# A change to a kernel

A Trainium2 kernel in Tile. Each change is traced through the code before it is run; then its result is given, and at the end why.

## The inputs

From the reference program:

~~~python
D_MODEL = 2048
BATCH = 1
SEQ = 128
DEPTH = 1
DEC_BATCH = 1
DEC_SEQ = 256
PAST_LEN = 128
GRID_W = 64
HEAD_DIM = 128
W_A = D_MODEL // 4
W_B = D_MODEL // 4
W_C = D_MODEL // 4
W_D = D_MODEL // 4
N_HEADS_A = W_A // HEAD_DIM
N_HEADS_B = W_B // HEAD_DIM
N_GROUPS_D = 4
GROUP_D = W_D // N_GROUPS_D
POOL_WINDOWS = (2, 4, 8, 16)
CHUNK_A = 64
CHUNK_B = 128
CONV_W = 3
D_FF = 5632
EPS = 1e-6
SPLIT_SIZES = (W_A,) * 5 + (W_B,) * 2 + (W_C,) * 3 + (W_D,)
D_IN = sum(SPLIT_SIZES)
SPLIT_POINTS = [int(v) for v in np.cumsum(SPLIT_SIZES)[:-1]]
kernel_name = 'hymba_style_diffusion_hgrn2_sgu_conv_pool_step'
_first_inputs = setup_inputs
_narrow_inputs = setup_inputs
~~~

The reference program's inputs, by name, type and shape:

~~~text
x_prompt: float32 [1, 128, 2048]
x_sample: float32 [1, 256, 2048]
c: float32 [1, 2048]
state_hgrn: float32 [1, 1, 2, 4, 128, 128]
c_ctx: float32 [2048]
w_ada: float32 [1, 2048, 12288]
b_ada: float32 [1, 12288]
norm_mix: float32 [1, 2048]
norm_ffn: float32 [1, 2048]
w_in: float32 [1, 2048, 5632]
lb_logits: float32 [1, 2, 512]
hgrn_norm: float32 [1, 512]
sgu_norm: float32 [1, 512]
w_sgu: float32 [1, 4, 128, 128]
b_sgu: float32 [1, 4, 128]
w_conv_c: float32 [1, 3, 512]
w_pool: float32 [1, 4, 128, 128]
pool_scale: float32 [1, 512]
w_out: float32 [1, 2048, 2048]
w_up: float32 [1, 2048, 11264]
w_conv_ffn: float32 [1, 3, 11264]
w_down: float32 [1, 5632, 2048]
norm_final: float32 [2048]
~~~

## The kernel

This version passes the check below. Parts that the changes do not touch are left out, as marked.

~~~python
import numpy as np
import concourse.bass as bass
import concourse.tile as tile
from concourse import mybir
from concourse._compat import with_exitstack
F32 = mybir.dt.float32
F32R = mybir.dt.float32r
U8 = mybir.dt.uint8
AF = mybir.ActivationFunctionType
ALU = mybir.AluOpType
PSUM = bass.MemoryType.PSUM
P = 128
D = 2048
KD = D // P
T = 384
TP = 128
TS = 256
NG = 3
D_FF = 5632
GRID_W = 64
EPS = 1e-6
RANGES = ((0, TP, 0), (TP, T, 1))
WINDOWS = (2, 4, 8, 16)
LEVELS = (1, 2, 4, 8, 16, 32, 64)
PAD = 8
PW = PAD + TP + 2 * PAD + TS + PAD
OFF = (PAD, PAD + TP + 2 * PAD)
W_V, W_GBV, W_U, W_DX, W_CC, W_CH, W_CB, W_H0 = range(8)
N_WIN = 11
ROUNDS = ((0, 2), (2, 6), (6, 16))
ADA_PE = ((3, (0, 1)), (2, (1,)), (4, (0,)))
ADA_LAST = (4, (1,))
ADA_DVE = ((2, (0, 1)), (5, (0, 1, 2, 3)))
START = (((0,),), ((1,), (2,)), ((3, 4), (5, 6), (7,)))
START_DVE = ()
PARTS = ((0, 16), (16, 14), (30, 14))
SMALLS = (
    ("c", 32), ("norm_mix", 16), ("norm_ffn", 16), ("norm_final", 16), ("b_ada", 96),
    ("hgrn_norm", 4), ("sgu_norm", 4), ("pool_scale", 4), ("lb", 8),
    ("wcc", 12), ("wcf", 264),
)
T_DMA = 1.46
TABLES = (AF.Silu, AF.Sigmoid, AF.Gelu_apprx_tanh, AF.Exp, AF.Sqrt)
T_MM = 0.165
T_MM512 = 0.218
class Engine:
    def __init__(self, eng, pipe, key, fixed, slow, fast, quick):
        self._e, self._p, self._k = eng, pipe, key
        self._f, self._s, self._q, self._quick = fixed, slow, fast, quick
    table = None
    def __getattr__(self, name):
        f = getattr(self._e, name)
# ... lines 53 to 55 left out
        def call(*args, **kw):
# ... lines 57 to 61 left out
            if name == "activation":
                cost += 0.09 * any(not isinstance(kw.get(x, 0.0), float) for x in ("scale", "bias"))
                func = kw.get("func", args[2])
                if func in TABLES and func != self.table:
                    self.table, cost = func, cost + 1.28
            self._p.book(self._k, cost)
            return f(*args, **kw)
        return call
class Pipe:
    def __init__(self, nc, pools, look_dma, look_split, backlog):
        self.nc = nc
        self.V = Engine(nc.vector, self, "d", 0.075, 1.04e-3, 0.52e-3, ("tensor_copy", "tensor_scalar"))
        self.S = Engine(nc.scalar, self, "a", 0.1, 0.83e-3, 0.83e-3, ())
        self.pools = pools
        self.LD, self.LS = look_dma, look_split
        self.backlog = backlog
        self.chunks = []
        self.threads = []
        self.now = 0.0
        self.clock = {"d": 0.0, "a": 0.0, "q": 12.0}
        self.end = 0.0
    def add(self, **chunk):
        self.chunks.append(chunk)
    def book(self, key, cost):
        self.clock[key] = max(self.clock[key], self.now) + cost
        self.end = max(self.end, self.clock[key])
    def dma(self, c):
        raw = self.pools["raw" if c.get("spare") is None else "spare"].tile([P, 1024], F32, tag="raw", name="raw")
        self.nc.sync.dma_start(raw, c["src"])
        c["raw"] = raw
        self.clock["q"] = max(self.clock["q"], self.now) + T_DMA
        c["there"] = self.clock["q"] + 2.0
    def split(self, c):
        if not c.get("split", True):
            return 0
        def gen():
            c["hi"] = self.pools["hi"].tile([P, 1024], F32R, tag="hi", name="whi")
            c["lo"] = self.pools["lo"].tile([P, 1024], F32R, tag="lo", name="wlo")
            self.S.copy(c["hi"], c["raw"])
            yield
            self.V.tensor_sub(c["lo"], c["raw"], c["hi"].bitcast(F32))
        c["gen"] = gen()
        self.threads.insert(sum(t[0] in self.splits for t in self.threads), [c["gen"], c["there"]])
        self.splits.append(c["gen"])
        return 1
    splits = []
    hold = True
    def spawn(self, gen, delay=0.0):
        self.threads.append([gen, self.clock[delay] + 0.1 if isinstance(delay, str) else self.now + delay])
    def start(self, gen):
        self.spawn(gen)
        self.step(self.threads[-1])
    def step(self, th):
        self.end = self.now
        try:
            wait = next(th[0])
        except StopIteration:
            self.threads.remove(th)
            if th[0] in self.splits:
                self.splits.remove(th[0])
            return False
        th[1] = self.clock[wait] + 0.1 if isinstance(wait, str) else max(self.end, self.now) + (wait or 0.1)
        return True
    def run_threads(self):
        for th in list(self.threads):
            own = th[0] in self.splits
            if own and self.hold:
                continue
            while th in self.threads and th[1] <= self.now and (own or max(self.clock["d"], self.clock["a"]) - self.now < self.backlog):
                self.step(th)
    def finish(self, gen=None):
        while True:
            left = [th for th in self.threads if gen is None or th[0] is gen]
            if not left:
                return
            for th in left:
                while self.step(th):
                    pass
    def run(self):
        n = len(self.chunks)
        nxt, ahead, loaded = 0, 0, 0
        for i in range(-1, n):
            while loaded < n:
                first = self.chunks[loaded].get("spare")
                if first is not None and i < first:
                    break
                if first is None and sum(c.get("spare") is None for c in self.chunks[i + 1:loaded]) >= self.LD:
                    break
                self.dma(self.chunks[loaded])
                loaded += 1
            while nxt < loaded and ahead < self.LS + (i >= 0):
                ahead += self.split(self.chunks[nxt])
                nxt += 1
# ... lines 155 to 162 left out
                self.run_threads()
            if c.get("gen"):
                self.finish(c["gen"])
            for cost in c["mm"](c):
                self.now += cost
                self.run_threads()
            self.chunks[i] = c = {"spare": c.get("spare")}
@with_exitstack
def trunk(ctx, tc, a, o):
    nc = tc.nc
    const = ctx.enter_context(tc.tile_pool(name="const", bufs=1))
    wp = ctx.enter_context(tc.tile_pool(name="wp", bufs=1))
    sp = ctx.enter_context(tc.tile_pool(name="sp", bufs=20))
    hp = ctx.enter_context(tc.tile_pool(name="hp", bufs=1))
    tmp = ctx.enter_context(tc.tile_pool(name="tmp", bufs=2))
    psa = ctx.enter_context(tc.tile_pool(name="psa", bufs=5, space=PSUM))
    psm = ctx.enter_context(tc.tile_pool(name="psm", bufs=3, space=PSUM))
    class WPool:
        def __init__(self, bufs):
            self.bufs = bufs
        def tile(self, *args, **kw):
            return wp.tile(*args, bufs=self.bufs, **kw)
    class Spare:
        def tile(self, shape, dtype, tag, name):
            return sp.tile(shape, dtype, tag="s", name=name)
    pipe = Pipe(nc, {"spare": Spare(), "raw": WPool(5), "hi": WPool(3), "lo": WPool(3)}, 5, 2, 2.5)
    V, S, G, PE, SY = pipe.V, pipe.S, nc.gpsimd, nc.tensor, nc.sync
    def slot(name, dtype=F32, shape=(P, 4, T)):
        return sp.tile(list(shape), dtype, tag="s", name=name)
    def row_tile(name):
        return tmp.tile([P, T], F32, name=name, tag="t", bufs=3)
    def wide(name):
        return hp.tile([P, 512], F32, name=name, tag="v2", bufs=4)
    def pair(name):
        return hp.tile([P, 2, T], F32, name=name, tag="kq", bufs=6)
    def acc(name):
        return psa.tile([P, 512], F32, tag="acc", name=name)
    def misc(name):
        return psm.tile([P, 512], F32, tag="m", name=name)
    def pe(cost, out, *args, **kw):
        PE.matmul(out, *args, **kw)
        pipe.now += cost
    n_small = sum(n for _, n in SMALLS)
    x = [slot(f"x{i}") for i in range(4)]
    sm = const.tile([P, n_small], F32, name="sm")
    posr = const.tile([P, 32], F32, name="posr")
    pos = wide("pos")
    misc_c = const.tile([P, 2 * P], F32, name="misc_c")
    def load_x(i, t, q):
        q.dma_start(t, a["xT"][i * 512:(i + 1) * 512].rearrange("(k p) t -> p k t", p=P))
    load_x(0, x[0], SY)
    SY.dma_start(posr, a["pos_r"].rearrange("p k c -> p (k c)"))
    SY.dma_start(sm, a["smalls"])
    S.dma_start(misc_c, a["misc"])
    load_x(1, x[1], SY)
    S.dma_start(pos, a["pos_c"].rearrange("p k c -> p (k c)"))
    load_x(2, x[2], SY)
    load_x(3, x[3], SY)
    ident = misc_c[:, 0:P]
    ones = misc_c[:, P:2 * P]
    one1 = misc_c[:, P:P + 1]
    at, off = {}, 0
    for name, n in SMALLS:
        at[name] = sm[:, off:off + n]
        off += n
    cvec = at["c"].rearrange("p (k v) -> p k v", v=2)
    b_ada = at["b_ada"].rearrange("p (i k) -> p i k", k=KD)
    wcc = at["wcc"].rearrange("p (m w) -> p m w", w=3)
    wcf = at["wcf"].rearrange("p (m w) -> p m w", w=3)
    eps = const.tile([P, 1], F32, name="eps")
    G.memset(eps, EPS)
    mhalf = const.tile([P, 4], F32, name="mhalf")
    G.memset(mhalf, -0.5)
    masks = const.tile([P, 8, P], U8, name="masks")
    mix = {}
    sqacc = const.tile([P, T], F32, name="sqacc")
    mods = const.tile([P, 6, KD, 2], F32, name="mods")
    def late_constants():
        for i in range(2):
            m = wide("mload")
            G.dma_start(m, a["masks"][:, 512 * i:512 * (i + 1)])
            V.tensor_copy(masks[:, 4 * i:4 * i + 4].rearrange("p l t -> p (l t)"), m)
    def mixer_weights():
        t = slot("mixw", shape=(P, 12, P))
        mix["wsT"], mix["wpl"], mix["bsg"] = t[:, 0:4], t[:, 4:8], t[:, 8:12]
        G.dma_start(mix["wsT"], a["w_sguT"].rearrange("h s p -> s h p"))
        G.dma_start(mix["wpl"], a["w_pool"].rearrange("g i o -> i g o"))
        G.dma_start(mix["bsg"], a["b_sgu"].rearrange("(o n) -> o n", o=1).to_broadcast([P, 512]).rearrange("q (h p) -> q h p", h=4))
    def mixer_state():
        mix["st0"] = slot("st0", shape=(P, 8, P))
        G.dma_start(mix["st0"], a["state"].rearrange("d h k v -> k (d h) v"))
    lb8 = at["lb"]
    lbt = const.tile([P, 4, 8], F32, name="lbt")
# ... lines 256 to 260 left out
    lb = lbt[:, 0]
    V.tensor_sub(lb, lbt[:, 2], lbt[:, 2])
    omlb = lbt[:, 1]
    V.tensor_scalar(out=omlb, in0=lb, scalar1=-1.0, scalar2=1.0, op0=ALU.mult, op1=ALU.add)
    pick = const.tile([P, 64], F32, name="pick")
    G.memset(pick, 0.0)
    G.memset(pick[:, 31:32], 1.0)
    svp = const.tile([P, 64], F32, name="svp")
# ... lines 269 to 271 left out
    def mean_square_rows(ps, sq):
        for g in range(NG):
            pe(0.21, ps[:, g:g + 1], sq[:, g * P:(g + 1) * P], one1, start=True, stop=True)
    def rstd_of(ps, n, count, name):
        r = tmp.tile([P, n], F32, name=f"{name}_r")
        V.tensor_scalar(out=r, in0=ps[:, 0:n], scalar1=1.0 / count, scalar2=EPS, op0=ALU.mult, op1=ALU.add)
        q = tmp.tile([P, n], F32, name=f"{name}_q")
        G.tensor_tensor(out=q, in0=r, in1=mhalf[:, 0:n], op=ALU.pow)
        return q
    def diags(q):
        out = []
        for g in range(NG):
            dg = tmp.tile([P, P], F32, name="dg", bufs=3)
            V.tensor_scalar(out=dg, in0=ident, scalar1=q[:, g:g + 1], scalar2=None, op0=ALU.mult)
            out.append(dg)
        return out
    def broadcast_rows(dst, dgs):
        for g in range(NG):
            pe(0.22, dst[:, g * P:(g + 1) * P], ones, dgs[g], start=True, stop=True)
    bc1 = tmp.tile([P, T], F32, name="bc1", bufs=1)
    def add_pos(xt, i, pos, posr):
        lat = xt[:, :, TP:T].rearrange("p k (r c) -> p k r c", c=GRID_W)
        if i < 2:
            add = posr[:, 16 * i:16 * i + 16].rearrange("p (k c) -> p k c", c=4).unsqueeze(3).to_broadcast([P, 4, 4, GRID_W])
        else:
            add = pos[:, 256 * (i - 2):256 * (i - 1)].rearrange("p (k c) -> p k c", c=GRID_W).unsqueeze(2).to_broadcast([P, 4, 4, GRID_W])
        for k in range(4):
            V.tensor_add(lat[:, k], lat[:, k], add[:, k])
    n1 = {}
    def input_squares(i):
        add_pos(x[i], i, pos, posr)
        n1[i] = slot("sq0")
        S.activation(n1[i], x[i], AF.Square)
    def input_pairs(i):
        V.tensor_add(n1[i][:, 0:2], n1[i][:, 0:2], n1[i][:, 2:4])
    def input_sums(i):
        if i == 0:
            n1["ps"] = misc("ps_n1")
        for k in range(2):
            PE.matmul(n1["ps"][:, 0:T], ones, n1[i][:, k], start=i == 0 and k == 0, stop=i == 3 and k == 1)
    def input_norm():
        v1 = row_tile("v1")
        S.activation(v1, n1["ps"][:, 0:T], AF.Sqrt, bias=eps, scale=1.0 / D)
        V.reciprocal(bc1, v1)
    def columns(ps, n, place):
        tr = tmp.tile([P, 8, 32], F32, name="tr")
        V.transpose(tr[:, 0:n].rearrange("p j c -> p (j c)"), ps[:, 0:32 * n])
        j0 = 0
        for i, k0, m in place:
            dst = mods[:, i, k0:k0 + m]
            V.tensor_add(dst, tr[:, j0:j0 + m, 0:2], b_ada[:, i, k0:k0 + m].unsqueeze(2).to_broadcast([P, m, 2]))
            if i in (1, 4):
                nm = at["norm_mix" if i == 1 else "norm_ffn"][:, k0:k0 + m]
                V.scalar_tensor_tensor(out=dst, in0=dst, scalar=1.0, in1=nm.unsqueeze(2).to_broadcast([P, m, 2]), op0=ALU.add, op1=ALU.mult)
            j0 += m
    ada_ps = {}
    def ada_pe(src, key, k0, nk, place, then=None):
        w = 256 // nk
        def mm(c):
            if k0 == 0:
                ada_ps[key] = misc("ps_ada")
            ps = ada_ps[key]
            raw = c["raw"].rearrange("p (k s n) -> p k s n", k=nk, s=4)
            for k in range(k0, k0 + nk):
                for s in range(4):
                    PE.matmul(ps[32 * s:32 * s + 32, 0:w], svp[:, 2 * k:2 * k + 32], raw[:, k - k0, s], start=k == 0, stop=k == KD - 1, tile_position=(0, 32 * s))
                yield 0.07 + w * 0.00167
            if k0 + nk == KD:
                def later():
                    columns(ada_ps.pop(key), w // 32, place)
                    yield
                    if then:
                        then()
                pipe.spawn(later(), 0.2)
        return dict(src=src, mm=mm, split=False)
    def ada_mod_pe(i, halves=(0, 1)):
        return [ada_pe(a["w_ada_pe"][i - 2, h, k], (i, h), k, 1, [(i, 8 * h, 8)]) for h in halves for k in range(KD)]
    ada_acc, pending = {}, []
    def ada_dve(src, key, k2, place, then=None):
        def mm(c):
            raw = c["raw"].rearrange("p (k n) -> p k n", k=2)
            if k2 == 0:
                while len(pending) > 1:
                    pipe.finish(pending.pop(0))
                ada_acc[key] = [wide("aacc0"), wide("aacc1")]
            t = ada_acc[key]
            for kk in range(2):
                k = 2 * k2 + kk
                for v in range(2):
                    if k == 0:
                        V.tensor_scalar(out=t[v], in0=raw[:, kk], scalar1=sv[:, k, v:v + 1], scalar2=None, op0=ALU.mult)
                    else:
                        V.scalar_tensor_tensor(out=t[v], in0=raw[:, kk], scalar=sv[:, k, v:v + 1], in1=t[v], op0=ALU.mult, op1=ALU.add)
            if k2 == 7:
                def later():
                    ps = misc("ps_mod")
                    for v in range(2):
                        for s in range(4):
                            PE.matmul(ps[32 * s:32 * s + 32, 0:P], pick[:, 31 - v:63 - v], t[v][:, s * P:(s + 1) * P], start=v == 0, stop=v == 1, tile_position=(0, 32 * s))
                    pipe.now += 0.56
                    yield 0.4
                    columns(ps, 4, place)
                    yield
                    if then:
                        then()
                pending.append(later())
                pipe.spawn(pending[-1], "d")
            yield 0.0
        return dict(src=src, mm=mm, split=False)
    def ada_mod_dve(i, q4s):
        return [ada_dve(a["w_ada_dve"][i - 2, q4, k2], (i, q4), k2, [(i, 4 * q4, 4)]) for q4 in q4s for k2 in range(8)]
    def mm_a(out, wh, wl, xh, xl, first, last):
        PE.matmul(out, wh, xh, start=first, stop=False)
        PE.matmul(out, wh, xl, start=False, stop=False)
        PE.matmul(out, wl, xh, start=False, stop=last)
    def mm_b(out, xh, xl, wh, wl, first, last):
        PE.matmul(out, xh, wh, start=first, stop=False)
        PE.matmul(out, xh, wl, start=False, stop=False)
        PE.matmul(out, xl, wh, start=False, stop=last)
    def split_affine(src, hi, lo, A, B, bc):
        t = row_tile("ht")
        V.tensor_mul(t, src, bc)
        yield
        for t0, t1, v in RANGES:
            S.activation(t[:, t0:t1], t[:, t0:t1], AF.Identity, scale=A[:, v:v + 1], bias=B[:, v:v + 1])
        S.copy(hi, t)
        yield
        V.tensor_sub(lo, t, hi.bitcast(F32))
    def split_into(hi, lo, src):
        S.copy(hi, src)
        V.tensor_sub(lo, src, hi.bitcast(F32))
    hh, hl = [None] * 4, [None] * 4
    def h_slots(i, name):
        hh[i] = slot(f"{name}h{i}", F32R)
        hl[i] = slot(f"{name}l{i}", F32R)
    h_done, h_queue, h_workers = set(), [], []
    def h_worker():
        while h_queue:
            yield from h_make(h_queue.pop(0))
        h_workers.pop()
    def h_make(j):
        if j % 4 == 0:
            h_slots(j // 4, "h")
        yield from split_affine(x[j // 4][:, j % 4], hh[j // 4][:, j % 4], hl[j // 4][:, j % 4], mods[:, 1, j], mods[:, 0, j], bc1)
        h_done.add(j)
    z = {}
    yh, yl = [None] * 4, [None] * 4
    ya = []
    def y_slots(i):
        yh[i] = slot(f"yh{i}", F32R)
        yl[i] = slot(f"yl{i}", F32R)
    def need_h(n):
        while not all(k in h_done for k in range(n)):
            for th in list(pipe.threads):
                if th[0] not in pipe.splits:
                    pipe.step(th)
                    if pipe.hold:
                        break
    def win_group(grp, rnd, evac):
        k_lo, k_hi = ROUNDS[rnd]
        token_major = grp in (W_V, W_GBV)
        n_acc, width = (NG, 512) if token_major else (4, T)
        accs = []
        out = []
        for k0 in range(k_lo, k_hi, 2):
            def pre(k0=k0):
                if rnd < 2 or grp == 0:
                    need_h(k0 + (1 if pipe.hold else 2))
                if rnd == 2 and k0 == k_lo:
                    if grp == 0:
                        mixer_weights()
                    if grp == W_CC:
                        late_constants()
                    if grp == W_CB:
                        mixer_state()
            def mm(c, k0=k0):
                if k0 == k_lo:
                    accs.extend(acc(f"acc{m}") for m in range(n_acc))
                    if rnd == 0:
                        z[grp] = slot(f"z{grp}", shape=(P, n_acc, width))
                hi = c["hi"].rearrange("p (k n) -> p k n", k=2)
                lo = c["lo"].rearrange("p (k n) -> p k n", k=2)
                order = [(m, kk) for m in range(n_acc) for kk in range(2)]
                if pipe.hold:
                    pipe.hold = False
                    order.sort(key=lambda t: t[1])
                for m, kk in order:
                    w = slice(m * P, (m + 1) * P)
                    k = k0 + kk
                    need_h(k + 1)
                    xh, xl = hh[k // 4][:, k % 4], hl[k // 4][:, k % 4]
                    if token_major:
                        mm_b(accs[m], xh[:, w], xl[:, w], hi[:, kk], lo[:, kk], k == k_lo, k == k_hi - 1)
                        yield 3 * T_MM512
                    else:
                        mm_a(accs[m][:, 0:T], hi[:, kk, w], lo[:, kk, w], xh, xl, k == k_lo, k == k_hi - 1)
                        yield 3 * T_MM
                    if k == k_hi - 1:
                        evac(z[grp], m, accs[m][:, 0:width])
            out.append(dict(src=a["w_in"][grp, k0 // 2], mm=mm, pre=pre))
        return out
    def ev_first(zt, m, t):
        S.copy(zt[:, m], t)
    def ev_add(zt, m, t):
        V.tensor_add(zt[:, m], t, zt[:, m])
    def ev_gbv(zt, m, t):
        ev_add(zt, m, t)
        S.activation(zt[:, m], zt[:, m], AF.Gelu_apprx_tanh)
        if m == NG - 1:
            ms = tmp.tile([P, 4], F32, name="ms")
            for g in range(NG):
                S.activation(wide("junk"), zt[:, g], AF.Square, accum_out=ms[:, g:g + 1])
            q = rstd_of(ms, NG, 512, "sg")
            for g in range(NG):
                S.activation(zt[:, g], zt[:, g], AF.Copy, scale=q[:, g:g + 1])
    def ev_u(zt, m, t):
        ev_add(zt, m, t)
        S.activation(zt[:, m], zt[:, m], AF.Gelu_apprx_tanh)
        if m == 3:
            pipe.spawn(sgu(zt), "a")
    def sgu(u):
        gb = z.pop(W_GBV)
        for h in range(4):
            ps = misc("ps_sgu")
            for g in range(NG):
                pe(0.22, ps[:, g * P:(g + 1) * P], gb[:, g, h * P:(h + 1) * P], mix["wsT"][:, h], start=True, stop=True)
            yield
            t = row_tile("sgt").rearrange("p (g t) -> p g t", g=NG)
            V.scalar_tensor_tensor(out=t, in0=ps[:, 0:T].rearrange("p (g t) -> p g t", g=NG), scalar=at["sgu_norm"][:, h:h + 1],
                                   in1=mix["bsg"][:, h].unsqueeze(1).to_broadcast([P, NG, P]), op0=ALU.mult, op1=ALU.add)
            V.tensor_mul(u[:, h], t.rearrange("p g t -> p (g t)"), u[:, h])
            yield
    def ev_dx(zt, m, t):
        ev_add(zt, m, t)
        if m == 3:
            pipe.spawn(pool(z.pop(W_DX)), "d")
    def pool(d):
        inv = slot("inv")
        G.dma_start(inv.rearrange("p m t -> p (m t)"), a["invcnt"].rearrange("(o n) -> o n", o=1).to_broadcast([P, 4 * T]))
        yield 3.0
        y_slots(3)
        for m in range(4):
            w = WINDOWS[m]
            pad = wide("padx")
            G.memset(pad[:, 0:PW], 0.0)
            for (t0, t1, v) in RANGES:
                S.copy(pad[:, OFF[v]:OFF[v] + t1 - t0], d[:, m, t0:t1])
            yield
            cur, nxt, step = pad, wide("pads"), 1
            while step < w:
                n = PW - 2 * step + 1
                V.tensor_add(nxt[:, 0:n], cur[:, 0:n], cur[:, step:step + n])
# ... lines 524 to 531 left out
            pe(0.65, ps[:, 0:T], mix["wpl"][:, m], d[:, m], start=True, stop=True)
            sc = at["pool_scale"][:, m:m + 1]
            S.activation(yh[3][:, m], ps[:, 0:T], AF.Identity, scale=sc)
            yield
            V.scalar_tensor_tensor(out=yl[3][:, m], in0=ps[:, 0:T], scalar=sc, in1=yh[3][:, m].bitcast(F32), op0=ALU.mult, op1=ALU.subtract)
            yield
    def conv3(dst, src, w, m):
        for (t0, t1, v) in RANGES:
            V.scalar_tensor_tensor(out=dst[:, t0 + 1:t1], in0=src[:, t0:t1 - 1], scalar=w[:, m, 0:1], in1=dst[:, t0 + 1:t1], op0=ALU.mult, op1=ALU.add)
            V.scalar_tensor_tensor(out=dst[:, t0:t1 - 1], in0=src[:, t0 + 1:t1], scalar=w[:, m, 2:3], in1=dst[:, t0:t1 - 1], op0=ALU.mult, op1=ALU.add)
    def ev_ch(zt, m, t):
        ev_add(zt, m, t)
        V.tensor_mul(z[W_CC][:, m], z[W_CC][:, m], zt[:, m])
        S.activation(zt[:, m], z[W_CC][:, m], AF.Copy, scale=wcc[:, m, 1:2])
        if m == 3:
            pipe.spawn(conv(z[W_CC], zt), "a")
    def conv(cc, yc):
        for m in range(4):
            conv3(yc[:, m], cc[:, m], wcc, m)
            yield
        z.pop(W_CC)
    def ev_cb(zt, m, t):
        ev_add(zt, m, t)
        if m == 3:
            def mul():
                yc = z[W_CH]
                for m in range(4):
                    V.tensor_mul(yc[:, m], yc[:, m], zt[:, m])
                    yield
                z.pop(W_CB)
            pipe.spawn(mul(), "d")
    def ev_head(zt, m, t, hd):
        ev_add(zt, m, t)
        if m in (1, 2):
            c = 4 * (m - 1) + hd
            S.activation(zt[:, m], zt[:, m], AF.Sigmoid)
            S.activation(zt[:, m], zt[:, m], AF.Identity, scale=omlb[:, c:c + 1], bias=lb[:, c:c + 1])
        if m == 3:
            S.activation(zt[:, m], zt[:, m], AF.Silu)
            pipe.spawn(hgrn(zt, hd), "a")
    so = o["state"]
    def hgrn(zt, hd):
        z.pop(W_H0 + hd)
        vt, st0 = z[W_V], mix["st0"]
        Q, F, B = zt[:, 0], zt[:, 1], zt[:, 2]
        wk = slot("hw")
        Vf, Vb, Uf, Ub = wk[:, 0], wk[:, 1], wk[:, 2], wk[:, 3]
        kq = pair("kq")
        KM, QM = kq[:, 0], kq[:, 1]
        S.activation(Vf, F, AF.Copy, scale=-1.0, bias=1.0)
        S.activation(Vb, B, AF.Copy, scale=-1.0, bias=1.0)
        V.tensor_mul(Uf, Q, F)
        V.tensor_mul(Ub, Q, B)
        yield
        V.tensor_add(KM, Vf, Vb)
        yield
        sc = Q.rearrange("p (g t) -> p g t", g=NG)
        def products(km, qm):
            ps = misc("ps_sc")
            for g in range(NG):
                s = slice(g * P, (g + 1) * P)
                pe(0.22, ps[:, s], km[:, s], qm[:, s], start=True, stop=True)
            return ps
        def merge(ps, lev):
            V.copy_predicated(sc, masks[:, lev].unsqueeze(1).to_broadcast([P, NG, P]), ps[:, 0:T].rearrange("p (g t) -> p g t", g=NG))
        def halves(ap, b):
            v = ap.rearrange("p (n two b) -> p n two b", two=2, b=b)
            return v[:, :, 0], v[:, :, 1]
# ... lines 600 to 602 left out
        yield
        for lev, b in enumerate(LEVELS):
            n = T // (2 * b)
            (vf0, _), (_, vb1) = halves(Vf, b), halves(Vb, b)
            (_, uf1), (ub0, _) = halves(Uf, b), halves(Ub, b)
            (k0, k1), (q0, q1) = halves(KM, b), halves(QM, b)
            S.copy(k0, vf0)
            S.copy(k1, vb1)
            S.copy(q0, ub0)
            S.copy(q1, uf1)
            yield
            ps = products(KM, QM)
# ... lines 615 to 624 left out
        pt = misc("ps_vt")
        for i, (vv, g) in enumerate(((Vf, 0), (Vb, 0), (Vf, 1), (Vb, 2))):
            PE.transpose(pt[:, i * P:(i + 1) * P], vv[:, g * P:(g + 1) * P], ident)
        pipe.now += 0.8
        vT = wide("vT")
        S.copy(vT, pt)
        yield
        pS = misc("ps_st")
        for i, g in enumerate((0, 0, 1, 2)):
            pe(0.22, pS[:, i * P:(i + 1) * P], vT[:, i * P:(i + 1) * P], vt[:, g, hd * P:(hd + 1) * P], start=True, stop=True)
        sn = wide("sn")
        S.copy(sn[:, 0:2 * P], pS[:, 0:2 * P])
        G.dma_start(so[0:2, hd].rearrange("d k v -> k d v"), sn[:, 0:2 * P].rearrange("p (d v) -> p d v", d=2))
        yield
        for d, (tt, g) in enumerate(((F, 1), (B, 2))):
            V.scalar_tensor_tensor(out=sn[:, (2 + d) * P:(3 + d) * P], in0=st0[:, 4 * d + hd], scalar=tt[:, g * P:g * P + 1],
                                   in1=pS[:, (2 + d) * P:(3 + d) * P], op0=ALU.mult, op1=ALU.add)
        yield
        po = misc("ps_o")
        for g in range(NG):
            s = slice(g * P, (g + 1) * P)
            parts = [(vt[:, g, hd * P:(hd + 1) * P], sc[:, g])]
            if g == 1:
                parts += [(st0[:, hd], Uf[:, s]), (sn[:, 3 * P:4 * P], Ub[:, s])]
            if g == 2:
                parts += [(sn[:, 2 * P:3 * P], Uf[:, s]), (st0[:, 4 + hd], Ub[:, s])]
            for i, (l, r) in enumerate(parts):
                pe(0.22, po[:, s], l, r, start=i == 0, stop=i == len(parts) - 1)
        osb, o2 = KM, QM
        S.activation(o2, po[:, 0:T], AF.Square)
        S.copy(osb, po[:, 0:T])
        yield
        pm = misc("ps_ms")
        mean_square_rows(pm, o2)
        yield
        qn = rstd_of(pm, NG, P, "hg")
        yield 0.8
        dgs = diags(qn)
        yield
        pb = misc("ps_bc")
        broadcast_rows(pb, dgs)
        if not ya:
            ya.append(slot("ya"))
        V.tensor_mul(osb, osb, zt[:, 3])
        yield
        V.scalar_tensor_tensor(out=ya[0][:, hd], in0=osb, scalar=at["hgrn_norm"][:, hd:hd + 1], in1=pb[:, 0:T], op0=ALU.mult, op1=ALU.mult)
        yield
    def merge_streams(main, side, rate):
        due, side = 0.0, list(side)
        for c in main:
            pipe.add(**c)
            due += rate
            while due >= 1.0 and side:
                pipe.add(**side.pop(0))
                due -= 1.0
        return side
    def rounds(rnd, evac):
        return [c for g in range(N_WIN) for c in win_group(g, rnd, evac)]
    def ada_start(j2):
        def then():
            h_queue.extend((2 * j2, 2 * j2 + 1))
            for _ in range(2 - len(h_workers)):
                h_workers.append(1)
                pipe.spawn(h_worker())
        place = [(0, 2 * j2, 2), (1, 2 * j2, 2)]
        if j2 in START_DVE:
            return [ada_dve(a["w_ada_1"][j2, k2], (0, j2), k2, place, then) for k2 in range(8)]
        return [ada_pe(a["w_ada_1"][j2, k2], (0, j2), 2 * k2, 2, place, then) for k2 in range(8)]
    for rnd, (k0, k1) in enumerate(ROUNDS):
        ada = [c for j2s in START[rnd] for cs in zip(*[ada_start(j2) for j2 in j2s]) for c in cs]
        if rnd == 0:
            side = [dict(c, spare=-1) for c in ada]
        else:
            main = rounds(rnd - 1, ev_first if rnd == 1 else ev_add)
            side = merge_streams(main, ada, len(ada) / (len(main) - 1.0))
        for c in side:
            pipe.add(**c)
    evs = {W_V: ev_add, W_GBV: ev_gbv, W_U: ev_u, W_DX: ev_dx, W_CC: ev_add, W_CH: ev_ch, W_CB: ev_cb}
    last = []
    for g in range(N_WIN):
        last += win_group(g, 2, evs.get(g) or (lambda zt, m, t, hd=g - W_H0: ev_head(zt, m, t, hd)))
    side_dve = [c for i, q4s in ADA_DVE if i == 2 for c in ada_mod_dve(i, q4s)]
    side_pe = [c for i, hs in ADA_PE for c in ada_mod_pe(i, hs)]
    mixed = []
    while side_dve or side_pe:
        if side_dve:
            mixed.append(side_dve.pop(0))
        for _ in range(2):
            if side_pe:
                mixed.append(side_pe.pop(0))
    side2 = merge_streams(last, mixed, 1.2)
    x2, sq_left, FF = [None] * 4, [], {}
    def load_pos():
        P2["pos"] = wide("pos2")
        G.dma_start(P2["pos"], a["pos_c"].rearrange("p k c -> p (k c)"))
    P2 = {}
    def x_pos(i):
        add_pos(x2[i], i, P2["pos"], posr)
        yield
    def residual(t, m, gi):
        if gi == 2:
            pipe.finish(P2[m // 4])
        for t0, t1, v in RANGES:
            V.scalar_tensor_tensor(out=x2[m // 4][:, m % 4, t0:t1], in0=t[:, t0:t1], scalar=mods[:, gi, m, v:v + 1],
                                   in1=x2[m // 4][:, m % 4, t0:t1], op0=ALU.mult, op1=ALU.add)
    def squares(m):
        def gen():
            xt = x2[m // 4][:, m % 4]
            if m == 0:
                S.activation(sqacc, xt, AF.Square)
                return
            sq = row_tile("sq")
            S.activation(sq, xt, AF.Square)
            yield
            V.tensor_add(sqacc, sqacc, sq)
            sq_left.pop()
        if m:
            sq_left.append(m)
        pipe.spawn(gen(), "d")
    def split_y(i, src):
        y_slots(i)
        for m in range(4):
            split_into(yh[i][:, m], yl[i][:, m], src[:, m])
    def wout_group(q4, ks, first, last):
        accs = []
        out = []
        for n, k0 in enumerate(ks):
            def pre(n=n):
                if first and q4 == 0:
                    if n == 0:
                        split_y(2, z.pop(W_CH))
                        load_pos()
                        for i in range(4):
                            x2[i] = slot(f"xr{i}")
                            load_x(i, x2[i], G)
                            P2[i] = x_pos(i)
                            pipe.spawn(P2[i], 8.0 + 3.0 * i)
                    if n == 2:
                        split_y(1, z.pop(W_U))
                if last and q4 == 0 and n == 0:
                    pipe.finish()
                    split_y(0, ya.pop())
                    z.pop(W_V)
            def mm(c, n=n, k0=k0):
                if n == 0:
                    accs.extend(acc(f"acc{m}") for m in range(4))
                hi = c["hi"].rearrange("p (k n) -> p k n", k=2)
                lo = c["lo"].rearrange("p (k n) -> p k n", k=2)
                for m in range(4):
                    w = slice(m * P, (m + 1) * P)
                    for kk in range(2):
                        k = k0 + kk
                        mm_a(accs[m][:, 0:T], hi[:, kk, w], lo[:, kk, w], yh[k // 4][:, k % 4], yl[k // 4][:, k % 4],
                             n == 0 and kk == 0, n == len(ks) - 1 and kk == 1)
                        yield 3 * T_MM
                    if n == len(ks) - 1:
                        residual(accs[m], 4 * q4 + m, 2)
                        if last:
                            squares(4 * q4 + m)
            out.append(dict(src=a["w_out"][q4, k0 // 2], mm=mm, pre=pre))
        return out
    main = [c for q4 in range(4) for c in wout_group(q4, (12, 14, 8, 10, 4, 6), True, False)]
    side2 = merge_streams(main, side2, len(side2) / 22.0)
    for c in side2:
        pipe.add(**c)
    room = len(pipe.chunks)
    for q4 in range(4):
        for c in wout_group(q4, (0, 2), False, True):
            pipe.add(**c)
    last_mm = pipe.chunks[-1]["mm"]
    def then_norm(c):
        yield from last_mm(c)
        FF["norm"] = norm_h2()
        pipe.spawn(FF["norm"])
    pipe.chunks[-1]["mm"] = then_norm
    for c in ada_mod_pe(*ADA_LAST):
        pipe.add(**dict(c, spare=room))
    gh, gl = {}, {}
    def norm_rows():
        while sq_left:
            yield 0.3
        ps = misc("ps_n2")
        mean_square_rows(ps, sqacc)
        yield 0.3
        q = rstd_of(ps, NG, D, "n2")
        yield 0.9
        dgs = diags(q)
# ... lines 812 to 814 left out
        yield 0.2
        S.copy(bc1, bc[:, 0:T])
        FF["bc"] = bc, bc1
    def norm_h2():
# ... lines 819 to 821 left out
        def rest(k0):
            for k in range(k0, KD, 2):
                if hh2[k // 4] is None:
                    h_slots(k // 4, "h2")
                    hh2[k // 4] = True
                yield from split_affine(x2[k // 4][:, k % 4], hh[k // 4][:, k % 4], hl[k // 4][:, k % 4], mods[:, 4, k], mods[:, 3, k], bc_ps[:, 0:T] if k < 2 else bc)
                h_done.add(k)
        hh2 = [None] * 4
        for k0 in range(2):
            pipe.spawn(rest(k0))
    def g_slots(n):
        for i in range((n + 3) // 4):
            gh[i] = slot(f"gh{i}", F32R)
            gl[i] = slot(f"gl{i}", F32R)
    def up_group(part, i):
        b0, kb = PARTS[part][0] + 2 * i, 2 * i
# ... lines 838 to 840 left out
            def pre(k2=k2):
                if k2 == 0 and i == 0:
                    if part == 0:
                        pipe.finish(FF["norm"])
                    g_slots(PARTS[part][1])
                if part == 0 and i == 0:
                    need_h(min(2 * k2 + 4, KD))
            def mm(c, k2=k2):
                if k2 == 0:
                    accs.extend([acc("acc0"), None, acc("acc2"), None])
                    accs[1], accs[3] = acc("acc1"), misc("acc3")
                hi = c["hi"].rearrange("p (k n) -> p k n", k=2)
                lo = c["lo"].rearrange("p (k n) -> p k n", k=2)
                for m in (0, 2, 1, 3):
                    w = slice(m * P, (m + 1) * P)
                    for kk in range(2):
                        k = 2 * k2 + kk
                        mm_a(accs[m][:, 0:T], hi[:, kk, w], lo[:, kk, w], hh[k // 4][:, k % 4], hl[k // 4][:, k % 4], k == 0, k == KD - 1)
                        yield 3 * T_MM
                    if k2 == 7 and m >= 2:
                        pipe.start(glu(accs[m - 2][:, 0:T], accs[m][:, 0:T], b0 + m - 2, kb + m - 2))
            out.append(dict(src=a["w_up"][b0 // 2, k2], mm=mm, pre=pre))
        return out
    def glu(av, ag, blk, kb):
# ... lines 865 to 868 left out
        S.activation(yg, cg, AF.Copy, scale=wcf[:, 44 + blk, 1:2])
        S.activation(yv, cv, AF.Copy, scale=wcf[:, blk, 1:2])
# ... lines 871 to 881 left out
        yield
    def down_group(part, q4):
        b0, n = PARTS[part]
        accs = []
        out = []
        for k2 in range(n // 2):
            def pre(k2=k2):
                if q4 == 0 and k2 == n // 2 - 1:
                    pipe.finish()
            def mm(c, k2=k2):
                if k2 == 0:
                    accs.extend(acc(f"acc{m}") for m in range(4))
                hi = c["hi"].rearrange("p (k n) -> p k n", k=2)
                lo = c["lo"].rearrange("p (k n) -> p k n", k=2)
                for m in range(4):
                    w = slice(m * P, (m + 1) * P)
                    for kk in range(2):
                        k = 2 * k2 + kk
                        mm_a(accs[m][:, 0:T], hi[:, kk, w], lo[:, kk, w], gh[k // 4][:, k % 4], gl[k // 4][:, k % 4], k == 0, k == n - 1)
                        yield 3 * T_MM
                    if k2 == n // 2 - 1:
                        residual(accs[m], 4 * q4 + m, 5)
                        if part == len(PARTS) - 1:
                            squares(4 * q4 + m)
# ... lines 906 to 915 left out
        for q4 in range(4):
# ... lines 917 to 927 left out
    for _ in norm_rows():
# ... lines 929 to 932 left out
        V.scalar_tensor_tensor(out=xt, in0=xt, scalar=at["norm_final"][:, m:m + 1], in1=bc_ps[:, 0:T] if m == 0 else bc, op0=ALU.mult, op1=ALU.mult)
# ... lines 934 to 950 left out
        for t0, t1, _ in RANGES:
# ... lines 952 to 958 left out
    def tiles(v):
        return np.ascontiguousarray(v.reshape(8, P, -1).transpose(1, 0, 2))
    return {"pos_r": tiles(pr), "pos_c": tiles(pc), "masks": masks.reshape(P, 8 * P), "invcnt": inv.reshape(-1), "misc": mi}
def _chunks(w, nk, cols):
    k = w.shape[0] // P
    out = []
    for cs in cols:
        g = np.concatenate([w[:, c0:c1] for c0, c1 in cs], 1)
        out.append(g.reshape(k // nk, nk, P, -1).transpose(0, 2, 1, 3).reshape(k // nk, P, -1))
    return np.stack(out)
def _weights(i):
    def cut(n, width, base=0):
        return [[(base + c, base + c + width)] for c in range(0, n, width)]
    def strips(nk, cols, tiles):
        c = _chunks(wa, nk, cols)
        return c.reshape(*c.shape[:3], nk, tiles, 4, 32).swapaxes(4, 5).reshape(c.shape)
# ... lines 975 to 989 left out
    def col(v):
        v = np.asarray(v).reshape(-1)
        return v.reshape(-1, P).T
# ... lines 993 to 1013 left out
def kernel(**inputs):
# ... lines 1015 to 1018 left out
    ins = {n: nc.dram_tensor(f"in_{n}", v.shape, mybir.dt.from_np(v.dtype), kind="ExternalInput").ap() for n, v in arrays.items()}
    outs = {
        "yT": nc.dram_tensor("out_yT", (D, T), F32, kind="ExternalOutput").ap(),
        "state": nc.dram_tensor("out_state", (2, 4, P, P), F32, kind="ExternalOutput").ap(),
# ... lines 1023 to 1031 left out
~~~

## The check

Each version is built for the chip and then run in the instruction-level simulator with its race detector on. The run must end, and the outputs must be finite and agree with the reference within bounds. A version can fail by a data race, a semaphore race, a deadlock, NaN or inf, wrong values, a read of memory that it has not written, or a refusal by the build. The simulator fills memory that was never written with NaN and refuses most reads of bytes that still belong to an earlier tile. Tile gives a tile its slot at its first write; tiles of one tag take their slots in the order in which the code first writes them, while other ready work may be reordered; a deadlock over slots is found when the kernel is built. The race detector takes semaphore waits and drains, with what follows from them, as order. Queue order serves between TensorE's matmuls and transposes, except in the row-tile case below; on another engine it does not order a compute instruction's write after an earlier compute instruction's read, whatever the distance. It also counts as data races, when nothing orders them, two engines on one PSUM bank and 32-partition quadrant, reads included; two matmuls from different row tiles of one tiling mode into one bank and quadrant; and two Pool instructions in which different Q7 cores both read or both write the same 16 partitions, the cores being counted from each operand's start partition. A wait on an engine's compute instruction covers its earlier compute instructions. Most reads of SBUF or PSUM bytes last written under another tensor's name are refused, padding included.

## Change 1, to the kernel above

~~~diff
--- before.py
+++ after.py
@@ -397,9 +397,6 @@
         S.copy(hi, t)
         yield
         V.tensor_sub(lo, t, hi.bitcast(F32))
-    def split_into(hi, lo, src):
-        S.copy(hi, src)
-        V.tensor_sub(lo, src, hi.bitcast(F32))
     hh, hl = [None] * 4, [None] * 4
     def h_slots(i, name):
         hh[i] = slot(f"{name}h{i}", F32R)
@@ -416,7 +413,6 @@
         h_done.add(j)
     z = {}
     yh, yl = [None] * 4, [None] * 4
-    ya = []
     def y_slots(i):
         yh[i] = slot(f"yh{i}", F32R)
         yl[i] = slot(f"yl{i}", F32R)
@@ -476,20 +472,30 @@
         V.tensor_add(zt[:, m], t, zt[:, m])
     def ev_gbv(zt, m, t):
         ev_add(zt, m, t)
-        S.activation(zt[:, m], zt[:, m], AF.Gelu_apprx_tanh)
         if m == NG - 1:
-            ms = tmp.tile([P, 4], F32, name="ms")
-            for g in range(NG):
-                S.activation(wide("junk"), zt[:, g], AF.Square, accum_out=ms[:, g:g + 1])
-            q = rstd_of(ms, NG, 512, "sg")
-            for g in range(NG):
-                S.activation(zt[:, g], zt[:, g], AF.Copy, scale=q[:, g:g + 1])
+            pipe.spawn(sgu_norm(zt), "d")
+    def sgu_norm(zt):
+        ms = tmp.tile([P, 4], F32, name="ms")
+        for g in range(NG):
+            S.activation(zt[:, g], zt[:, g], AF.Gelu_apprx_tanh)
+            yield False
+        for g in range(NG):
+            S.activation(wide("junk"), zt[:, g], AF.Square, accum_out=ms[:, g:g + 1])
+            yield False
+        yield "a"
+        q = rstd_of(ms, NG, 512, "sg")
+        yield 0.9
+        for g in range(NG):
+            S.activation(zt[:, g], zt[:, g], AF.Copy, scale=q[:, g:g + 1])
+            yield False
     def ev_u(zt, m, t):
         ev_add(zt, m, t)
-        S.activation(zt[:, m], zt[:, m], AF.Gelu_apprx_tanh)
         if m == 3:
-            pipe.spawn(sgu(zt), "a")
+            pipe.spawn(sgu(zt), "d")
     def sgu(u):
+        for h in range(4):
+            S.activation(u[:, h], u[:, h], AF.Gelu_apprx_tanh)
+            yield False
         gb = z.pop(W_GBV)
         for h in range(4):
             ps = misc("ps_sgu")
@@ -562,18 +568,21 @@
             pipe.spawn(mul(), "d")
     def ev_head(zt, m, t, hd):
         ev_add(zt, m, t)
-        if m in (1, 2):
-            c = 4 * (m - 1) + hd
-            S.activation(zt[:, m], zt[:, m], AF.Sigmoid)
-            S.activation(zt[:, m], zt[:, m], AF.Identity, scale=omlb[:, c:c + 1], bias=lb[:, c:c + 1])
         if m == 3:
-            S.activation(zt[:, m], zt[:, m], AF.Silu)
-            pipe.spawn(hgrn(zt, hd), "a")
+            pipe.spawn(hgrn(zt, hd), "d")
     so = o["state"]
     def hgrn(zt, hd):
         z.pop(W_H0 + hd)
         vt, st0 = z[W_V], mix["st0"]
         Q, F, B = zt[:, 0], zt[:, 1], zt[:, 2]
+        for d, y in enumerate((F, B)):
+            S.activation(y, y, AF.Sigmoid)
+        yield False
+        for d, y in enumerate((F, B)):
+            c = 4 * d + hd
+            S.activation(y, y, AF.Identity, scale=omlb[:, c:c + 1], bias=lb[:, c:c + 1])
+        S.activation(zt[:, 3], zt[:, 3], AF.Silu)
+        yield
         wk = slot("hw")
         Vf, Vb, Uf, Ub = wk[:, 0], wk[:, 1], wk[:, 2], wk[:, 3]
         kq = pair("kq")
@@ -663,12 +672,15 @@
         yield
         pb = misc("ps_bc")
         broadcast_rows(pb, dgs)
-        if not ya:
-            ya.append(slot("ya"))
+        if yh[0] is None:
+            y_slots(0)
         V.tensor_mul(osb, osb, zt[:, 3])
         yield
-        V.scalar_tensor_tensor(out=ya[0][:, hd], in0=osb, scalar=at["hgrn_norm"][:, hd:hd + 1], in1=pb[:, 0:T], op0=ALU.mult, op1=ALU.mult)
-        yield
+        V.scalar_tensor_tensor(out=osb, in0=osb, scalar=at["hgrn_norm"][:, hd:hd + 1], in1=pb[:, 0:T], op0=ALU.mult, op1=ALU.mult)
+        yield
+        S.copy(yh[0][:, hd], osb)
+        yield
+        V.tensor_sub(yl[0][:, hd], osb, yh[0][:, hd].bitcast(F32))
     def merge_streams(main, side, rate):
         due, side = 0.0, list(side)
         for c in main:
@@ -744,7 +756,9 @@
     def split_y(i, src):
         y_slots(i)
         for m in range(4):
-            split_into(yh[i][:, m], yl[i][:, m], src[:, m])
+            S.copy(yh[i][:, m], src[:, m])
+            yield
+            V.tensor_sub(yl[i][:, m], src[:, m], yh[i][:, m].bitcast(F32))
     def wout_group(q4, ks, first, last):
         accs = []
         out = []
@@ -752,18 +766,19 @@
             def pre(n=n):
                 if first and q4 == 0:
                     if n == 0:
-                        split_y(2, z.pop(W_CH))
+                        for i, src in ((2, W_CH), (1, W_U)):
+                            P2["y", i] = split_y(i, z.pop(src))
+                            pipe.spawn(P2["y", i])
                         load_pos()
                         for i in range(4):
                             x2[i] = slot(f"xr{i}")
                             load_x(i, x2[i], G)
                             P2[i] = x_pos(i)
                             pipe.spawn(P2[i], 8.0 + 3.0 * i)
-                    if n == 2:
-                        split_y(1, z.pop(W_U))
+                    if n in (2, 4):
+                        pipe.finish(P2["y", 3 - n // 2])
                 if last and q4 == 0 and n == 0:
                     pipe.finish()
-                    split_y(0, ya.pop())
                     z.pop(W_V)
             def mm(c, n=n, k0=k0):
                 if n == 0:
~~~

### Trace

1. The hunks, in order.
- H1: `split_into` is removed.
- H2: the list `ya` is removed, and with it one tile of tag "s".
- H3: `ev_gbv` only adds; Gelu, squares, `rstd_of` and scaling of `z[W_GBV]` move into the thread `sgu_norm`. It touches `ms` (tmp, 2 bufs), `wide("junk")` (tag "v2", 4 bufs), `sg_r` and `sg_q`.
- H4: the Gelu of `z[W_U]` moves to the head of `sgu`, spawned with "d".
- H5: Sigmoid, Identity and Silu on `zt[:, 1:4]` move from `ev_head` into `hgrn`.
- H6: `hgrn` scales `osb` in place and writes `yh[0][:, hd]` and `yl[0][:, hd]` (two F32R tiles, tag "s", 20 bufs).
- H7: `split_y` becomes a generator.
- H8: `split_y(2)` and `split_y(1)` are spawned at n == 0 and finished at n == 2 and 4; the late `split_y(0, ...)` is gone.

2. How does `step` treat `yield False`? `isinstance(False, str)` is false and `wait or 0.1` gives 0.1, the same as a bare `yield`. After a step `th[1]` exceeds `now`, so each thread takes at most one step per `run_threads`. Tile draws dependencies from program order, so what matters is the order in which the threads emit instructions.

3. Does `sgu` read `gb` before `sgu_norm` has emitted the scaling?
- `sgu_norm` needs 11 steps: three Gelus, three Squares, `yield "a"`, `rstd_of` with a 0.9 delay, then three Copies.
- It is spawned at the end of group 1, round 2.
- `sgu` is spawned at m == 3 of the last chunk of group 2. That group has chunks k0 = 6, 8, 10, 12, 14, each 8 × 3 × 0.165 = 3.96, so about 19.8 of model time and 40 calls of `run_threads`.
- Steps are gated by `max(d, a) - now < 2.5`. Side DVE chunks book about 4 × 0.6 = 2.4 each. At rate 1.2 with one in three on DVE, about two fall in this window. Scalar work of `sgu_norm` is about 9 × 0.55 + 1.28 = 6.2. Both stay well under 19.8.
- `sgu_norm` stands earlier in `pipe.threads` than `sgu`, and `sgu` spends four steps on Gelu before `z.pop(W_GBV)`.
The scaling is emitted long before the first `ps_sgu` matmul. The cost lines of `call` and lines 155 to 162 of `run` are left out.

4. Values in H3 and H4. Before the change each block got Gelu after its last add. Now the spawn comes at m == NG − 1 (or m == 3), after every `ev_add` of that group. Gelu runs once per block: g = 0, 1, 2 and h = 0 to 3. `ms[:, 0:3]` is written by `accum_out` before `rstd_of` reads `ps[:, 0:3]`; column 3 is never read. `junk` is written once and has no reader, so its slot frees at once.

5. Indices in H5. The old code used `c = 4 * (m - 1) + hd` for m = 1, 2. The new code uses `c = 4 * d + hd` with F = `zt[:, 1]` at d = 0 and B = `zt[:, 2]` at d = 1. For hd = 0 that gives 0 and 4; for hd = 3, 3 and 7. Sigmoid precedes Identity, and both precede `S.activation(Vf, F, ...)`. Silu precedes `V.tensor_mul(osb, osb, zt[:, 3])`. Switching between Sigmoid and Silu is safe: the Trainium skill, ScalarE: Activation LUTs, says the compiler back end places a table load before each activation that needs one.

6. H6, operands and writers.
- `osb` is `KM`, written over all T columns by `S.copy(osb, po[:, 0:T])`.
- The in-place `scalar_tensor_tensor` has one PSUM tensor input, `pb`. The Trainium skill, PSUM — Partial Sum Buffer, allows VectorE at most one such input.
- `yh[0] is None` holds only for the first head that reaches the line, and the test and `y_slots(0)` have no yield between them.
- Each head writes its own `[:, hd]`: hi by ScalarE, then lo from `osb` and hi.
- The readers are k = 0 to 3 in the `(0, 2)` groups. Their `pre` calls `pipe.finish()` at q4 == 0, n == 0, which drains all four heads.
The bytes are written under `yh0` and `yl0` before they are read.

7. H8, finish indices. `ks` = (12, 14, 8, 10, 4, 6). For n = 0, 1, k // 4 = 3, filled by `pool`. For n = 2, k = 8, 9 reads `yh[2]`, and the key is `3 - 2 // 2` = 2. For n = 4, k = 4, 5 reads `yh[1]`, and the key is 3 − 2 = 1. `finish` runs the generator to its end, including the last `tensor_sub` at m = 3. If the thread has already ended, `left` is empty. The keys `("y", i)` do not collide with `P2[i]` or `P2["pos"]`. This assumes `pre` runs before `mm`; that call is in the left-out lines of `run`.

8. Is `z[W_U]` final when `split_y(1)` now starts at n == 0? `sgu` starts at the end of group 2 with 13 steps. Groups 3 to 10 follow, 40 chunks or about 158 of model time. `mul` on `z[W_CH]` starts after group 6, with four groups to go. Both are emitted in full well ahead. `z.pop` only drops the dictionary entry; the generator keeps the tile.

9. Do the tag "s" slots suffice at n == 0 of the first `w_out` group? Live tiles:
- `z[W_V]`, `z[W_CH]`, `z[W_U]`: 3
- `st0`: 1; `mixw` was last read by `sgu` and `pool`
- `yh3`, `yl3`: 2
- `yh0`, `yl0`: 2, where `ya` was 1
- `z10` and its `hw`: 2, plus 2 more if head 2 is still running
- `xr0` to `xr3`: 4
- `yh2`, `yl2`, `yh1`, `yl1`: 4
That is 18, or 20 at the most. The eight `hh`/`hl` tiles are released by the last group-10 matmul, which is emitted earlier. Any slot wait then resolves against earlier instructions. During groups 8 to 10 the count is, with all eight h tiles taken as live although `hh[0]`/`hl[0]` have their last reads in round 1, 8 (h) + 3 + 1 + 2 + 2 + remaining z heads (at most 3) + `hw` (1 to 2) = 20 to 21 at first sight. `yh0` is written only at the end of head 0, a long thread that runs into group 8 or later. By then `z7` and its `hw` have had their last reads (`zt[:, 3]` just before, `Uf`/`Ub` at `ps_o`). Live z are 8, 9, 10 and at most one `hw`: with the eight h tiles again taken as live, 8 + 3 + 1 + 2 + 2 + 3 + 1 = 20, which fits. If head 0 ends later, a second `hw` may be wanted, and it waits for a release; the middle of `hgrn` is left out, so the timing cannot be fixed exactly.

10. Other tags. `pair` ("kq", 6 bufs) lives two steps longer per head; its other users are not printed. `pb` ("m") keeps the same last reader. Accumulators are released by `ev_add` as before. No manual semaphore is added or removed.

11. Weighing. Indices, writers and finishes close. The riskiest new access is the write of `yh[0]`/`yl[0]` while `hh`/`hl` are live, which brings tag "s" to at most 20 of 20 by step 9; an overflow would show as a slot deadlock at build. The reads of those tiles are closed by `pipe.finish()` under `if last and q4 == 0 and n == 0`. The forecast is a pass, with a deadlock as the possible fault.

Verdict before the run: it passes the check (chance of passing: 70 in 100).

### Result

The version deadlocked.

~~~text
DeadlockException: Deadlock detected!
Tile yl1_4722 (needed by I-4744, InstTensorTensor from kernel.py::68) is waiting for a slot of tag 's' of pool 'sp' (bufs=20); all of that tag's slots are held by hw_4090, hw_4420, st0_3337, xr0_4703, xr1_4705, xr2_4707, xr3_4709, yh0_4570, yh1_4721, yh2_4718, yh3_2920, yl0_4571, yl2_4719, yl3_2921, z0_271, z10_833, z2_369, z5_536, z8_711, z9_770.
Tile raw_4882 (needed by I-4883, InstDMACopy from kernel.py::90) is waiting for a slot of tag 'raw' (without tag= or offset=, a tile's tag is its name) of pool 'wp' (bufs=5); all of that tag's slots are held by raw_4689, raw_4699, raw_4767, raw_4828, raw_4841.
If the tiles on a line above must be live at the same time, raise bufs= for their tag or give some of them another tag.
  line 1039, in kernel: with tile.TileContext(nc) as tc, tc.manual_schedule():
~~~

## Trying a fix

Step 9 found this fault but let its count pass: with yl1_4722 as the 21st tile, the message's 20 holders include z8, z9, z10, two hw, z5, yh0, yl0 and xr0 to xr3. Deferring xr2 and xr3 to n == 4 supplies two slots and keeps both splits as threads.

~~~diff
--- before.py
+++ after.py
@@ -732,5 +732,5 @@
     P2 = {}
     def x_pos(i):
-        add_pos(x2[i], i, P2["pos"], posr)
+        add_pos(x2[i], i, P2.get("pos"), posr)
         yield
     def residual(t, m, gi):
@@ -770,12 +770,14 @@
                             P2["y", i] = split_y(i, z.pop(src))
                             pipe.spawn(P2["y", i])
+                    if n in (2, 4):
+                        pipe.finish(P2["y", 3 - n // 2])
+                    if n == 4:
                         load_pos()
-                        for i in range(4):
+                    if n in (0, 4):
+                        for i in range(n // 2, n // 2 + 2):
                             x2[i] = slot(f"xr{i}")
                             load_x(i, x2[i], G)
                             P2[i] = x_pos(i)
-                            pipe.spawn(P2[i], 8.0 + 3.0 * i)
-                    if n in (2, 4):
-                        pipe.finish(P2["y", 3 - n // 2])
+                            pipe.spawn(P2[i], 8.0 + 3.0 * (i - n // 2))
                 if last and q4 == 0 and n == 0:
                     pipe.finish()
~~~

Even with three hw live, the splits need 3 + 3 + 3 + 1 + 2 + 2 + 6 = 20 slots. At n == 4 both split sources are gone, so 18 plus xr2 and xr3 gives 20. Only i >= 2 reads the pos tile, so P2.get may give None to the first two. The risks are a fourth live hw, since the count has no slack, and pos2 meeting vT and sn in tag v2 at another moment. Both look less likely than a pass. Chance of passing: 78 in 100.

The patched version passed the check.

The run confirms that 2 deferred `xr` tiles are enough; the patched version was not run on a chip. It cures the fault for the check and keeps both split threads. It gives up the early loads of `xr2`, `xr3` and `pos2`. "Step 9 found this fault" is too strong: its 21 was for groups 8 to 10, and at `n == 0` it said "20 at the most". The "fourth live hw" has no head behind it there: `z7` is gone. The patch's counts rest on the left-out lines of `hgrn` placing no further tile of tag "s"; the message lists none under another name.

## Why change 1 failed

The rule comes from the code and the message: a tile beyond `bufs` needs a release that does not itself wait on that tile's writer. Here the blocked write is the first `V.tensor_sub` of `split_y(1)`, since only that line writes `yl[1]` and a tile takes its slot at its first write, and the subtractions and head steps that free slots are emitted after it.

Before the change, `split_y(2, ...)` was emitted whole ahead of the four `xr` tiles, `split_y(1, ...)` came only at `n == 2`, and `ya` took one slot.

On a chip. The build stops while the instructions are being ordered, so no program exists and nothing reaches a chip.

The trace in hindsight. Step 9 took the right tag at the right moment but capped it wrongly: "`z10` and its `hw`: 2, plus 2 more if head 2 is still running". It assumed that head 1 had ended, and the message lists `z8_711` as live. No printed line drains a head before `pipe.finish()` in the `last` groups, and `run_threads` holds threads back by `backlog`. With heads 1 to 3 live the bound is 16 + 3 `z` + 3 `hw` = 22; the patched version takes two `xr` off it.

"Any slot wait then resolves against earlier instructions" is false at this point: slots held by the split sources and the heads are freed by instructions emitted after the write of `yl1`.

Step 11 named the write of `yh[0]` beside `hh`/`hl` as riskiest. The message shows no overflow there, and the patched version passes with `y_slots(0)` as it was. The count behind it, "at most one `hw`" in step 9, was wrong all the same: `hw_4090` and `hw_4420` carry lower numbers than `yh0_4570` and are still held in the message.

Step 2's one step per call fails after `yield "a"` when ScalarE's clock lags `now`; the message does not point to it.

To carry over. When a change moves allocations of a shared tag earlier or keeps its tiles live longer, count as live every tile of each background thread that no printed `finish` has drained. If that bound exceeds `bufs`, check that enough slots are released by instructions that do not wait, through data or through queue order, on the write that needs the slot.
